# A change to a kernel

A Trainium2 kernel in raw Bass. Each change is traced through the code before it is run; then its result is given, and at the end why.

## The inputs

From the reference program:

~~~python
D_MODEL = 1024
BATCH = 1
SEQ = 256
DEPTH = 2
D_MIX = 2 * D_MODEL
SSD_WIDTH = D_MIX // 2
SSD_HEAD_DIM = 64
SSD_HEADS = SSD_WIDTH // SSD_HEAD_DIM
SSD_GROUPS = 2
SSD_STATE = 64
SSD_CONV = 4
SSD_CHUNK = 128
D_XBC = SSD_WIDTH + 2 * SSD_GROUPS * SSD_STATE
D_SSD_IN = SSD_WIDTH + D_XBC + SSD_HEADS
MLSTM_WIDTH = D_MIX // 4
MLSTM_HEAD_DIM = 128
MLSTM_HEADS = MLSTM_WIDTH // MLSTM_HEAD_DIM
MLSTM_CONV = 4
MLSTM_CHUNK = 128
D_MLSTM_IN = 2 * MLSTM_WIDTH + 2 * MLSTM_HEADS
RWKV_WIDTH = D_MIX // 4
RWKV_HEAD_DIM = 64
RWKV_HEADS = RWKV_WIDTH // RWKV_HEAD_DIM
RWKV_DECAY_RANK = 64
RWKV_AAA_RANK = 64
RWKV_GATE_RANK = 128
D_RWKV_IN = 3 * RWKV_WIDTH + RWKV_DECAY_RANK + RWKV_AAA_RANK + RWKV_GATE_RANK
D_IN = D_SSD_IN + D_MLSTM_IN + D_RWKV_IN
D_FF = 2816
FFN_HALF = 0.5
EPS = 1e-6
RWKV_GN_EPS = 64e-5
_first_inputs = first_inputs
_narrow_inputs = first_inputs
CTX_LEN = 256
GRID_W = 64
N_MIXERS = 2
FFN_DIM = 2816
N_FOURIER_GROUPS = 4
RET_HEADS = 4
N_MOD = 9
def setup_inputs(seed=0):
    out = dict(first_inputs(seed))
    for name, value in second_inputs(seed + 1).items():
        if name != "x":
            out[name + "_2"] = value
    return out
def setup_inputs(seed=0):
    import zlib
    import numpy as np
    out = dict(_drawn_inputs(seed))
    spreads = {}
    factors = {'ctx_2': 7.327,
     'c_ctx_2': 6.366,
     'ada_b_2': 8.0,
     'norm_g_2': 8.0,
     'final_g_2': 7.871,
     'four_b_2': 64.0,
     'ret_decay_2': 7.111}
    for name, (base, spread) in spreads.items():
        noise = np.random.default_rng([zlib.crc32(name.encode()), seed]).standard_normal(out[name].shape)
        drawn = base * np.exp(spread * noise) if base else spread * noise
        out[name] = jnp.asarray(drawn.astype(out[name].dtype))
    for name, factor in factors.items():
        out[name] = (out[name] * factor).astype(out[name].dtype)
    return out
~~~

## The kernel

This version passes the check below. Parts that the changes do not touch are left out, as marked.

~~~python
from contextlib import ExitStack
import numpy as np
import concourse.bass as bass
from concourse import mybir
F32 = mybir.dt.float32
F32R = mybir.dt.float32r
ALU = mybir.AluOpType
ACT = mybir.ActivationFunctionType
AX = mybir.AxisListType.X
P = 128
DECAY = float(np.exp(-0.5))
COLS1 = [("n1", 8), ("nm", 8), ("n2", 8), ("cw", 56), ("cb", 14), ("sn", 8), ("mn", 4), ("mu", 14),
         ("w0", 4), ("a0", 4), ("kk", 4), ("ka", 4), ("rk", 4), ("lw", 4), ("lb", 4)]
# ... lines 14 to 20 stand in the diff
    def __init__(self, sem):
        self.sem, self.n, self.at, self.counting = sem, 0, {}, True
class Part:
    def __init__(self, line, who):
        self.line, self.who = line, who
    def mark(self, *key):
        line = self.line
        line.n += 1
        if line.counting:
            line.at[(self.who, *key)] = line.at[(self.who, "end")] = line.n
        return line.sem, 1
    def __getitem__(self, key):
        key = (self.who, *key) if isinstance(key, tuple) else (self.who, key)
        return self.line.sem, self.line.at.get(key, 1) if self.line.counting else self.line.at[key]
    def ran(self):
        return (self.who, "end") in self.line.at
class Loads:
    def __init__(self, sem, count=1):
        self.sem, self.all = sem, (sem, 16 * count)
    def mark(self):
        return self.sem, 16
# ... lines 42 to 46 left out
class Engine:
    def __init__(self, eng, chained):
        self.eng, self.chained, self.seen, self.before = eng or Counting(), chained, {}, None
        self.counting = eng is None
    def wait_ge(self, sem, n):
        if n > self.seen.get(sem.name, 0):
            self.seen[sem.name] = n
            if not self.counting:
                self.eng.wait_ge(sem, n)
    def __call__(self):
        if self.chained and self.before:
            self.wait_ge(*self.before)
        return self.eng
    def mark(self, part, *key):
        inc = part.mark(*key)
        self.before = part.line.sem, part.line.n
        return inc
# ... lines 64 to 79 left out
def half(c):
    return slice((c % 2) * 256, (c % 2) * 256 + 256)
class Map:
    def __init__(self, nc, at, over=""):
        self.nc, self.at, self.name = nc, at, over
    def take(self, name, *shape, dt=F32):
        t = self.nc.alloc_sbuf_tensor_at(self.name + name, [P, *shape], dt, offset=self.at)
        self.at += (4 * int(np.prod(shape)) + 31) // 32 * 32
        assert self.at <= END
        return t[tuple(ALL for _ in range(len(shape) + 1))]
    def over(self, name):
        return Map(self.nc, self.at, self.name + name)
    def split(self, name, *shape):
        return self.take(name + "_h", *shape, dt=F32R), self.take(name + "_l", *shape, dt=F32R)
class Core:
    def __init__(self, nc, A, ctx):
# ... lines 96 to 107 stand in the diff
        self.mask2 = m.take("mask2", 2, 128)
        self.scanm = m.take("scanm", 256)
        self.cols = m.take("cols", NCOLS)
        self.rows = m.take("rows", 120)
# ... lines 112 to 115 left out
        self.free, self.end = m.at, END
# ... lines 117 to 128 left out
        self.xa = [self.xt[:, t, :] for t in range(2)]
        self.ring = [Loads(self.sem(f"ring{i}")) for i in range(RAW)]
        self.wac, self.wdv = Part(self.line("w", "hi"), 0), Part(self.line("w", "lo"), 0)
    def sem(self, name):
        return self.ctx.enter_context(self.nc.semaphore("s_" + name))
    def line(self, kind, engine):
        key = f"{kind}_{engine}"
        if key not in self.lines:
            self.lines[key] = Line(self.sem(key))
        return self.lines[key]
    def area(self, his=2):
        return Map(self.nc, self.free + (8192 if his == 3 else 0))
    def col(self, l, name, i=0, n=1):
        at = l * NCOL1
        for nm, w in COLS1:
            if nm == name:
                break
# ... lines 146 to 164 stand in the diff
        self.hislot, last = [], {}
        self.early, self.late = [[] for _ in self.order], [[] for _ in self.order]
        first = 0
        for w, (s, n, r, width, pos) in enumerate(self.weights):
            h = min(range(s.his), key=lambda i: last.get(i, -1))
            before = last.get(h)
# ... lines 171 to 174 left out
            free = self.weights[before][4] if before is not None else -1
            first = max(first, free)
            assert free < pos and first <= pos
            (self.late if free == first else self.early)[first].append(w)
# ... lines 179 to 209 stand in the diff
        self.ada.reduced = 0
    def run(self, name, e, split=None):
        going = {}
        for pos, which in enumerate(self.order):
            s = self.stages[which]
            if which not in going:
                going[which] = {"pe": s.tensor, "ac": s.scalar, "dv": s.vector, "po": s.gpsimd}[name](e)
            for w in self.early[pos] if split else ():
                split(e, w)
            next(going[which], None)
# ... lines 220 to 231 stand in the diff
    def ready(self, p, n):
        w = self.mine[n]
        p.wait_ge(*self.K.wdv[w])
        return self.K.high(w), self.K.low(w)
    def tensor(self, p):
        for _ in range(self.phases):
            yield
    scalar = vector = gpsimd = tensor
class Setup(Stage):
    def __init__(self, K):
        super().__init__(K, "set", "set")
        self.loads, self.late = Loads(K.sem("const"), 4), Loads(K.sem("late"), 2)
    def sync(self, sp):
        K, A = self.K, self.K.A
        sp().dma_start(K.xt, A["x"].rearrange("o (t p) d -> p (o t) d", p=P)).then_inc(*self.loads.mark())
        sp().dma_start(K.msk, A["c_msk"]).then_inc(*self.loads.mark())
        sp().dma_start(K.cols, A["c_cols"]).then_inc(*self.loads.mark())
        sp().dma_start(K.rows, A["c_rows"].broadcast_to([P, 120])).then_inc(*self.loads.mark())
# ... lines 250 to 253 left out
        K, A = self.K, self.K.A
# ... lines 255 to 259 left out
    def vector(self, v):
        v().memset(self.K.st[:, 500:501], -0.5).then_inc(*v.mark(self.dv, "half"))
        v.wait_ge(*self.loads.all)
        yield
    def gpsimd(self, g):
        g.wait_ge(*self.dv["half"])
        yield
class Ada(Stage):
    phases = 2 * 2 * 18 * 2 + 1
    def __init__(self, K, setup):
        super().__init__(K, "ada", "ada")
        self.setup, self.reduced = setup, 0
        for i in range(72):
            l, t, h = i // 36, i // 2 % 18, i % 2
            self.tiles[2 * i] = [(K.A["ada_w_2"][l, t, h], 2048)]
        self.banks = []
    def vector(self, v):
        K, acc = self.K, self.K.acc
# ... lines 278 to 284 stand in the diff
                if h == 0 and k == 0 and t:
                    self.bias(v, t - 1)
                v.wait_ge(*K.landed(self.mine[i]))
                for n in range(2):
                    s = K.sil[:, 4 * h + k, n:n + 1]
                    key = ("tile", i) if (k, n) == (3, 1) else ("sum", i, k, n)
                    if h == 0 and k == 0:
                        v().tensor_scalar(acc[:, n, :], w[:, k, :], s, None,
                                          ALU.mult).then_inc(*v.mark(self.dv, *key))
                    else:
                        v().scalar_tensor_tensor(out=acc[:, n, :], in0=w[:, k, :], scalar=s, in1=acc[:, n, :],
                                                 op0=ALU.mult, op1=ALU.add).then_inc(*v.mark(self.dv, *key))
# ... lines 297 to 300 left out
        K, l, c = self.K, t // 18, 4 * (t % 18)
# ... lines 302 to 306 left out
        K = self.K
# ... lines 308 to 329 left out
class Norm(Stage):
    def __init__(self, K, who, after, rows, hs, m, scale, bias=None, mod=None):
        super().__init__(K, "norm", who, after)
        self.rows, self.hs, self.scale, self.bias, self.mod = rows, hs, scale, bias, mod
        self.xs, self.o = m.take(who + "xs", len(rows), 1024), m.take(who + "no", 3, 512)
        n = len(rows)
        self.pairs = [[(c, 0), (c + 1, 0)] for c in range(0, 8, 2)] if n == 2 else [[(c, 0), (c, 1)] for c in range(8)]
    def ready(self, e, c):
        e.wait_ge(*self.dv["lo", c * len(self.pairs) // 8])
# ... lines 339 to 345 left out
        K = self.K
# ... lines 347 to 358 left out
    def scalar(self, a):
        K = self.K
# ... lines 361 to 366 left out
        for j, pair in enumerate(self.pairs):
            c, s = pair[1]
            a.wait_ge(*self.pe["tr", j, 1])
            if j >= 3:
                a.wait_ge(*self.dv["lo", j - 3])
# ... lines 372 to 375 left out
            else:
                a().activation(o, i, ACT.Copy, scale=self.scale(c, s)).then_inc(*a.mark(self.ac, "e", j))
            a.wait_ge(*self.dv["e", j])
            a().activation(self.hs[0][self.part(j)], self.out(j), ACT.Copy).then_inc(*a.mark(self.ac, "hi", j))
        yield
    def vector(self, v):
        K = self.K
# ... lines 383 to 402 left out
        K, at = self.K, 8 * (3 * j + 1)
# ... lines 404 to 406 left out
    def low(self, v, j):
        v.wait_ge(*self.ac["hi", j])
        v().tensor_tensor(self.hs[1][self.part(j)], self.out(j), self.hs[0][self.part(j)].bitcast(F32),
                          ALU.subtract).then_inc(*v.mark(self.dv, "lo", j))
# ... lines 411 to 416 left out
        g().tensor_tensor(r, r, self.K.st[:, 500:501].broadcast_to([P, n]), ALU.pow).then_inc(*g.mark(self.po, "r"))
        yield
# ... lines 419 to 431 stand in the diff
            for m in range(4):
                c = 8 * (3 * self.j + 2) + 4 * q + m
# ... lines 434 to 443 stand in the diff
            for m in range(4):
                x = mm(p, b[:, m * 128:(m + 1) * 128], self.K.ones, self.dg[:, m, :])
            x.then_inc(*p.mark(self.pe, "sum", i))
# ... lines 447 to 465 stand in the diff
        if h:
            x = self.rows[t][:, c]
            v().tensor_tensor(x, x, o, ALU.add).then_inc(*v.mark(s.dv, "add", k, t))
    def gpsimd(self, g, s, k, t, n):
        g.wait_ge(*s.dv["out", k, t, 0])
        x = self.rows[t][:, 0:512]
        g().tensor_tensor(x, x, self.rot[:, 0, :], ALU.add).then_inc(*g.mark(s.po, "add", n))
class Half:
    gates = None
    def __init__(self, rows):
        self.rows = rows
# ... lines 477 to 482 left out
def back_tiles(down, first, count):
    return [(down[(first + q) * 128:(first + q + min(2, count - q)) * 128, :].rearrange("(c p) n -> p c n", p=P),
             min(2, count - q) * 1024) for q in range(0, count, 2)]
class Ffn(Stage):
# ... lines 487 to 493 stand in the diff
        self.groups = []
        for k, count in enumerate(parts):
            for i in range(count):
                self.tiles[ph] = [(gu[j + i], 2048)]
                ph, n = ph + 1, n + 1
            tiles = back_tiles(down, j, count)
# ... lines 500 to 508 left out
        self.phases = ph
# ... lines 510 to 513 left out
        at = 4 * (k % 2) + 2 * (j % 2)
# ... lines 515 to 521 left out
    def tensor(self, p):
        K, nt, N, hs, hf = self.K, self.nt, 128 * self.nt, self.norm.hs, self.hf
        self.enter(p)
        n, J = 0, 0
        for k, count in enumerate(self.parts):
# ... lines 527 to 542 left out
                n, J = n + 1, J + 1
                yield
# ... lines 545 to 551 stand in the diff
                parts = []
                for i in group:
                    wh, wl = (w.rearrange("p (c n) -> p c n", n=1024) for w in self.ready(p, n + i - group[0]))
                    parts += [(2 * i + c, wh[:, c, :], wl[:, c, :]) for c in range(min(2, count - 2 * i))]
# ... lines 556 to 560 left out
                for at, ((j, wh, wl), t) in enumerate(order):
                    p.wait_ge(*self.dv["lo", J - count + j])
# ... lines 563 to 577 left out
    def scalar(self, a):
        N = 128 * self.nt
        self.enter(a)
        n, J = 0, 0
        for k, count in enumerate(self.parts):
            for j in range(count):
                s = self.rot[:, J % 3, :]
                gate, _ = self.pair(k, J)
                a.wait_ge(*self.pe["tile", n])
                if J >= 3:
                    a.wait_ge(*self.dv["lo", J - 3])
                a().activation(s, gate, ACT.Silu).then_inc(*a.mark(self.ac, "silu", J))
                a.wait_ge(*self.dv["mul", J])
                if k:
                    a.wait_ge(*self.backed(k - 1, self.nt - 1, 1))
                a().activation(self.hf[0][:, j, 0:N], s, ACT.Copy).then_inc(*a.mark(self.ac, "hi", J))
# ... lines 594 to 598 left out
    def vector(self, v):
        N = 128 * self.nt
        self.enter(v)
        J = 0
        for k, count in enumerate(self.parts):
            for j in range(count):
                s = self.rot[:, J % 3, :]
                _, up = self.pair(k, J)
# ... lines 607 to 609 left out
                v().tensor_tensor(self.hf[1][:, j, 0:N], s, self.hf[0][:, j, 0:N].bitcast(F32),
                                  ALU.subtract).then_inc(*v.mark(self.dv, "lo", J))
# ... lines 612 to 622 left out
        for k, count in enumerate(self.parts):
# ... lines 624 to 630 left out
class RowNorm(Stage):
    def __init__(self, K, who, after, gain, junk, src, result=None, ctx=None):
        super().__init__(K, "rows", who, after)
        self.gain, self.junk, self.src, self.result, self.ctx = gain, junk, src, result, ctx
        self.loaded, self.stored = Loads(K.sem(who + "_gain"), 2 if ctx is not None else 1), Loads(K.sem(who + "_out"))
    def scalar(self, a):
        K = self.K
        self.enter(a)
        a().dma_start(self.gain, self.src.unsqueeze(0).broadcast_to([P, 1024])).then_inc(*self.loaded.mark())
# ... lines 640 to 653 left out
        K = self.K
# ... lines 655 to 661 left out
    def store(self, sp):
        sp.wait_ge(*self.dv["x", 1])
        sp().dma_start(self.result.rearrange("o (t p) d -> p (o t) d", p=P), self.K.xt).then_inc(*self.stored.mark())
        sp.wait_ge(*self.stored.all)
class Mixer:
    def __init__(self, K, l):
        who = f"m{l}"
# ... lines 669 to 672 left out
        self.yT = m.take(who + "yT", 16, 256)
        out = m.over(who + "out")
        self.ys = out.split("ys", 16, 256)
# ... lines 676 to 695 left out
        self.S = scan.take("S", 4, 4, 64)
# ... lines 697 to 706 left out
        self.sm = Loads(K.sem(f"small{l}"), 6)
def project_t(s, p, hx, norm, q, n, bank):
    wh, wl = (w.rearrange("p (k n) -> p k n", k=8) for w in s.ready(p, n))
    for m in range(2):
        for k in range(8):
            norm.ready(p, k)
            c = slice(m * 128, (m + 1) * 128)
            x = mm3(p, bank[:, m * 256:(m + 1) * 256], wh[:, k, c], wl[:, k, c], hx[0][:, k, :], hx[1][:, k, :],
# ... lines 715 to 721 stand in the diff
        for q in range(7):
            self.tiles[q] = [(K.A["w_in_t"][l, q], 2048)]
# ... lines 724 to 731 left out
        K, A, l, small = self.K, self.K.A, self.l, self.M.small
# ... lines 733 to 747 left out
        K, us = self.K, self.M.us
# ... lines 749 to 759 left out
class Prep(Stage):
    def __init__(self, K, l, M, proj):
        super().__init__(K, "prep", f"prep{l}", [proj])
        self.l, self.M = l, M
        us = M.us
        self.r, self.k, self.v = us[:, 0:4, :], us[:, 4:8, :], us[:, 8:12, :]
        self.turns = [lambda c, T: M.KR[:, 2 * c + T, 0, :], lambda c, T: M.ab[:, c, T * 128:T * 128 + 128],
                      lambda c, T: self.k[:, c, T * 128:T * 128 + 128], lambda c, T: self.v[:, c, T * 128:T * 128 + 128]]
    def tensor(self, p):
        K, M, ps = self.K, self.M, self.K.ps
# ... lines 770 to 772 left out
        for c in range(4):
            mm(p, ps[c // 2][:, half(c)], K.bones, t1[:, c, :]).then_inc(*p.mark(self.pe, "ss", c))
# ... lines 775 to 782 left out
        for c in range(4):
            mm(p, ps[6 + c // 2][:, half(c)], K.bones, t1[:, c, :]).then_inc(*p.mark(self.pe, "rk", c))
        p.wait_ge(*self.dv["k"])
        for q, src in enumerate(self.turns):
            for T in range(2):
                n = 2 * q + T
                if n >= 6:
                    p.wait_ge(*(self.dv if T else self.ac)["turn", n - 6])
                for c in range(4):
                    x = p().transpose(ps[n % 6][:, c * 128:(c + 1) * 128], src(c, T), K.ident)
                x.then_inc(*p.mark(self.pe, "turn", n))
        yield
    def turned(self, n):
        M, (q, T), b = self.M, divmod(n, 2), self.K.ps[n % 6]
        return (M.KBV[:, T * 8:T * 8 + 8, 0:64], v64(b)) if q == 0 else ((M.bet, M.cht, M.vt)[q - 1][:, T, :], b[:, :])
    def scalar(self, a):
        K, M, l, ps = self.K, self.M, self.l, self.K.ps
# ... lines 800 to 818 left out
        a().activation(M.sgw, M.sgw, ACT.Exp, scale=-DECAY).then_inc(*a.mark(self.ac, "before"))
        a().activation(t2, M.cwb, ACT.Exp, scale=DECAY).then_inc(*a.mark(self.ac, "grow"))
        a.wait_ge(*self.dv["d4"])
        a().activation(t3, t3, ACT.Exp, scale=DECAY).then_inc(*a.mark(self.ac, "rest"))
        a().activation(M.Wc.rearrange("p c a -> p (c a)").unsqueeze(2), cw4[:, :, 63:64], ACT.Exp,
                       scale=-DECAY).then_inc(*a.mark(self.ac, "Wc"))
        a().activation(M.cwb, M.cwb, ACT.Exp, scale=-DECAY).then_inc(*a.mark(self.ac, "fall"))
# ... lines 826 to 831 left out
        K, M, l, ps = self.K, self.M, self.l, self.K.ps
# ... lines 833 to 879 left out
            v().tensor_copy(o, i).then_inc(*v.mark(D, "turn", n))
        yield
class Inv(Stage):
    phases = 14
    def __init__(self, K, l, M, prep):
        super().__init__(K, "inv", f"inv{l}", [prep])
        self.M = M
    def tensor(self, p):
        K, M, ps = self.K, self.M, self.K.ps
        E, D, A, G = self.pe, self.dv, self.ac, self.po
# ... lines 890 to 963 left out
        K, M, ps = self.K, self.M, self.K.ps
# ... lines 965 to 981 left out
        K, M, ps, D = self.K, self.M, self.K.ps, self.dv
# ... lines 983 to 1028 left out
        K, M, G = self.K, self.M, self.po
# ... lines 1030 to 1049 left out
class Scan(Stage):
    def __init__(self, K, l, M, inv):
        super().__init__(K, "scan", f"scan{l}", [inv])
        self.l, self.M = l, M
    def tensor(self, p):
        K, M, ps, E, D = self.K, self.M, self.K.ps, self.pe, self.dv
        S = M.S
# ... lines 1057 to 1101 left out
        M = self.M
# ... lines 1103 to 1113 left out
    def vector(self, v):
        K, M, l, ps, E, D = self.K, self.M, self.l, self.K.ps, self.pe, self.dv
        S = M.S
# ... lines 1117 to 1141 left out
        for q in range(2):
# ... lines 1143 to 1147 left out
            ys = M.yT[:, 12 + 2 * q:14 + 2 * q, :]
            v().tensor_tensor(ys, tmp, ys, ALU.add).then_inc(*v.mark(D, "skip", q))
# ... lines 1150 to 1156 stand in the diff
        for q in range(7):
            self.tiles[q] = [(K.A["w_in_t"][l, 7 + q], 2048)]
        for q in range(6):
            self.tiles[7 + q] = [(K.A["w_in_n"][l, q // 2, q % 2], 2048)]
        self.tiles[13] = [(K.A["w_in_s"][l], 192)]
    def tensor(self, p):
        K, M, ps, hx = self.K, self.M, self.K.ps, self.M.hx
# ... lines 1164 to 1190 left out
    def scalar(self, a):
        K, M, ps = self.K, self.M, self.K.ps
        self.enter(a)
        a.wait_ge(*self.dv["zero"])
        for q in range(7):
            a.wait_ge(*self.pe["tile", q])
            a().activation(M.uT[:, 2 * q:2 * q + 2, 3:259], v256(ps[q % 4]), ACT.Copy).then_inc(*a.mark(self.ac, "u", q))
# ... lines 1198 to 1214 left out
        for T in range(2):
            a().activation(M.dg[:, T, :], ps[T][:, 0:24], ACT.Copy).then_inc(*a.mark(self.ac, "dg", T))
        yield
    def vector(self, v):
        M = self.M
# ... lines 1220 to 1233 left out
    def conv(self, v, c):
        M, K = self.M, self.K
# ... lines 1236 to 1238 left out
        for k in range(1, 4):
            key = ("conv", c) if k == 3 else ("tap", c, k)
# ... lines 1241 to 1263 left out
        a().activation(t, t, ACT.Exp, scale=-1.0).then_inc(*a.mark(self.ac, "exp"))
        a().activation(t, t, ACT.Ln, bias=1.0).then_inc(*a.mark(self.ac, "ln"))
class Ssd(Turned):
    phases = 17
    def __init__(self, K, l, M, proj):
        super().__init__(K, "ssd", f"ssd{l}", [proj])
        self.l, self.M, self.proj = l, M, proj
        st = K.st
        self.dt, self.ad, self.acu, self.nac = (st[:, 64 + 32 * i:96 + 32 * i] for i in range(4))
        self.en, self.wd, self.xa1, self.nA = (st[:, 192 + 16 * i:208 + 16 * i] for i in range(4))
        self.gm, self.soft = st[:, 256:260], st[:, 440:472]
        self.groups = [M.yy[:, T, g * 512:(g + 1) * 512] for T in range(2) for g in range(2)]
    def tensor(self, p):
        K, M, ps, E, D, A = self.K, self.M, self.K.ps, self.pe, self.dv, self.ac
# ... lines 1278 to 1341 left out
        M = self.M
# ... lines 1343 to 1346 left out
        K, M, ps, E, D, A = self.K, self.M, self.K.ps, self.pe, self.dv, self.ac
# ... lines 1348 to 1385 left out
        K, M, ps, E, D, A = self.K, self.M, self.K.ps, self.pe, self.dv, self.ac
# ... lines 1387 to 1391 left out
        v().tensor_scalar(self.nA, self.nA, -1.0, None, ALU.mult).then_inc(*v.mark(D, "A"))
        v.wait_ge(*self.proj.ac["dg", 1])
        v().tensor_tensor(two(self.dt), M.dg[:, :, 0:16], bc(K.rows[:, R0:R0 + 16], 2), ALU.add).then_inc(*v.mark(D, "raw"))
# ... lines 1395 to 1420 left out
            v().tensor_tensor(x, x, bc(M.cb[:, g, T, :], 4), ALU.mult).then_inc(*v.mark(D, "M", n))
# ... lines 1422 to 1439 left out
    def segments(self, v, n):
        K, M, T, g, q = self.K, self.M, n // 4, n // 2 % 2, n % 2
# ... lines 1442 to 1444 left out
        for m in range(4):
            h = 16 * T + 8 * g + 4 * q + m
            key = ("dec", n) if m == 3 else ("seg", n, m)
# ... lines 1448 to 1451 left out
        M = self.M
# ... lines 1453 to 1459 left out
        K, M = self.K, self.M
# ... lines 1461 to 1463 left out
        for _ in range(5):
# ... lines 1465 to 1469 left out
        for _ in range(10):
# ... lines 1471 to 1476 left out
class Mlstm(Turned):
    phases = 23
    def __init__(self, K, l, M, proj):
        super().__init__(K, "ml", f"ml{l}", [proj])
        self.l, self.M, self.proj = l, M, proj
        rows = M.uT.rearrange("p a b -> p (a b)")
        part = lambda a, first, n: a[:, first:first + n].rearrange("p (a b) -> p a b", b=128)
        self.qT, self.kT = M.yT[:, 0:4, :], M.yT[:, 8:12, :]
        self.vt = M.yT[:, 4:8, :].rearrange("p a b -> p (a b)").rearrange("p (t a b) -> p t a b", t=2, b=128)
        self.Dm = [part(rows, 0, 512), part(rows, 512, 512)]
        self.Cs = part(rows, 1024, 512)
        self.hh = rows[:, 1536:2560].rearrange("p (a b) -> p a b", b=512)
        s8 = lambda i: K.st[:, 310 + 8 * i:318 + 8 * i]
        self.li, self.lf, self.bcu, self.mi, self.il, self.mt, self.wi, self.em, self.den, self.nl = (s8(i) for i in range(10))
        self.g8 = K.st[:, 390:406].rearrange("p (t h) -> p t h", t=2)
        self.bend, self.mpv, self.wend, self.t4 = (K.st[:, 406 + 4 * i:410 + 4 * i] for i in range(4))
        self.nmt, self.gm, self.soft = K.st[:, 422:430], K.st[:, 430:438], K.st[:, 472:480]
        self.rows = [self.hh[:, T, h * 128:(h + 1) * 128] for T in range(2) for h in range(4)]
    def tensor(self, p):
        K, M, ps, E, D, A = self.K, self.M, self.K.ps, self.pe, self.dv, self.ac
# ... lines 1497 to 1578 left out
        K, M, ps, E, D, A = self.K, self.M, self.K.ps, self.pe, self.dv, self.ac
# ... lines 1580 to 1588 left out
        a().activation(M.kt, v128(ps[4]), ACT.Copy, scale=sc).then_inc(*a.mark(A, "kt"))
# ... lines 1590 to 1630 left out
    def vector(self, v):
        K, M, ps, E, D, A = self.K, self.M, self.K.ps, self.pe, self.dv, self.ac
# ... lines 1633 to 1638 left out
        for _ in range(6):
# ... lines 1640 to 1643 left out
        v().tensor_scalar(two(lf), self.g8[:, :, 4:8], -1.0, None, ALU.mult).then_inc(*v.mark(D, "raw"))
# ... lines 1645 to 1710 left out
    def gpsimd(self, g):
        self.enter(g)
        for _ in range(21):
# ... lines 1714 to 1717 left out
                          ALU.pow).then_inc(*g.mark(self.po, "r"))
        yield
# ... lines 1720 to 1727 stand in the diff
            self.tiles[q] = tiles[q:q + 1] if q < 6 else tiles[6:8]
        self.last_of[6] = 7
    def tensor(self, p):
        K, ys = self.K, self.ys
        self.enter(p)
        n = 0
        for q in range(7):
# ... lines 1735 to 1740 left out
            for at, ((j, wh, wl), t) in enumerate(order):
                p.wait_ge(*self.dv["ys", j // 4])
# ... lines 1743 to 1752 left out
    def scalar(self, a):
        self.enter(a)
        for i in range(4):
            s = slice(4 * i, 4 * i + 4)
            a().activation(self.ys[0][:, s, :], self.yT[:, s, :], ACT.Copy).then_inc(*a.mark(self.ac, "ys", i))
        for _ in range(7):
            yield
    def vector(self, v):
        self.enter(v)
        for i in range(4):
            s = slice(4 * i, 4 * i + 4)
            v.wait_ge(*self.ac["ys", i])
            v().tensor_tensor(self.ys[1][:, s, :], self.yT[:, s, :], self.ys[0][:, s, :].bitcast(F32),
                              ALU.subtract).then_inc(*v.mark(self.dv, "ys", i))
# ... lines 1767 to 1773 left out
    def gpsimd(self, g):
        self.enter(g)
        for q in range(7):
            if q == 6:
                for t in range(2):
                    self.finish.gpsimd(g, self, 0, t, t)
            yield
class Whole(Half):
    def vector(self, v, s, k, t, h, bank, n):
# ... lines 1783 to 1789 stand in the diff
        self.row, self.d1, self.d2 = m.take("frow", 1024), m.take("fd1", 2, 512), m.take("fd2", 2, 512)
        self.rot, self.hT, self.Z = m.take("frot", 2, 256), m.take("fhT", 8, 256), m.take("fZ", 2, 4, 512)
        self.fs = m.split("fs", 8, 512)
        self.xs = self.Z.rearrange("p a b c -> p a (b c)")[:, :, 0:1024]
        self.loads = Loads(K.sem("four"), 3)
        for q, t in enumerate(back_tiles(K.A["four_w_2"][0], 0, 8)):
            self.tiles[2 + q] = [t]
# ... lines 1797 to 1801 left out
    def tensor(self, p):
        K, E = self.K, self.pe
        self.enter(p)
        K.ada.clear(p)
        for s in range(2):
            for i in range(24):
# ... lines 1808 to 1831 left out
                            x = mm(p, b[:, 0:256], self.Z[:, m, c // 2, o:o + 128], self.d2[:, m, h * 256:(h + 1) * 256],
                                   (m, h) == (0, 0), (m, h) == (1, 1))
# ... lines 1834 to 1840 stand in the diff
            for at, (jj, t) in enumerate(order):
                j, c = 2 * q + jj, slice(t * 128, (t + 1) * 128)
# ... lines 1843 to 1852 left out
    def scalar(self, a):
        K, E, A, l = self.K, self.pe, self.ac, self.l
# ... lines 1855 to 1858 left out
        for s in range(2):
# ... lines 1860 to 1871 left out
            for i in range(8, 16, 2):
                n, (t, g) = 24 * s + i, divmod(i - 8, 4)
                a.wait_ge(*E["use", n])
                a().activation(self.Z[:, t, g, :], self.bank(n)[:, :], ACT.Copy).then_inc(*a.mark(A, "e", n))
            for c in range(8):
                n = 24 * s + 16 + c
                a.wait_ge(*self.dv["e", n])
                a().activation(self.fs[0][:, c, s * 256:(s + 1) * 256], self.rot[:, c % 2, :],
                               ACT.Copy).then_inc(*a.mark(A, "hi", s, c))
            yield
        for _ in range(4):
            yield
    def vector(self, v):
        K, E, D, l = self.K, self.pe, self.dv, self.l
        self.enter(v)
        v.wait_ge(*K.ada.dv["mods", 18 * l + 17])
        for s in range(2):
# ... lines 1889 to 1903 left out
            for c in range(8):
# ... lines 1905 to 1909 left out
                v().tensor_tensor(self.fs[1][fs], o, self.fs[0][fs].bitcast(F32),
                                  ALU.subtract).then_inc(*v.mark(D, "lo", s, c))
# ... lines 1912 to 1919 left out
    def gpsimd(self, g):
# ... lines 1921 to 1927 left out
        for q in range(4):
            if q == 3:
                for t in range(4):
# ... lines 1931 to 1937 stand in the diff
        self.cs, self.cr, self.ex, self.Dc = (m.take("rcs", 2, 256), m.take("rcr", 2, 256), m.take("rex", 4),
                                              m.take("rDc", 4, 2, 256))
        self.qk, self.qr, self.t1 = (m.take(n, 2, 2, 256) for n in ("rqk", "rqr", "rt1"))
        self.kc, self.kfb = m.take("rkc", 2, 256), m.take("rkfb", 2, 2, 256)
        self.v, self.g, self.S = m.take("rv", 2, 2, 512), m.take("rg", 2, 512), m.take("rS", 2, 2, 512)
        self.MD, self.Mb = m.take("rMD", 2, 256), m.take("rMb", 2, 256)
        self.y = ct.rearrange("p a b -> p (a b)")[:, 0:1024].rearrange("p (a b) -> p a b", b=512)
        self.lg, self.dc = K.rows[:, 112:120], K.st[:, 280:284]
        self.mu, self.va = K.st[:, 284:286], K.st[:, 286:288]
        self.loads = Loads(K.sem("ret"), 4)
        for h in range(5):
            for i in range(6):
                n, ph = 6 * h + i, 6 * h + i if i < 2 or h == 4 else 2 + 6 * h + i - 2
                if n < 24:
                    self.tiles[n] = [(K.A["ret_w_in_2"][n // 2, n % 2], 2048)]
    def project(self, p, h, kh):
        K, hs = self.K, self.norm.hs
# ... lines 1955 to 1970 left out
    def tensor(self, p):
        K, ps, E, D, A, hs = self.K, self.K.ps, self.pe, self.dv, self.ac, self.norm.hs
# ... lines 1973 to 1976 left out
        for h in range(4):
            for vg in range(2):
                banks = (3, 4, 5, 6) if vg == 0 else (7, 3)
                for kh in range(2):
                    n = 6 * h + 2 + 2 * vg + kh
                    wh, wl = (w.rearrange("p (k n) -> p k n", k=4) for w in self.ready(p, n))
                    for t, b in enumerate(banks):
                        if kh == 0 and vg == 0 and h:
                            p.wait_ge(*(D["y", h - 1, 1], A["yT", h - 1, 0], A["yT", h - 1, 1], D["y", h - 1, 0])[t])
# ... lines 1986 to 2038 left out
        K, ps, E, D, A, C = self.K, self.K.ps, self.pe, self.dv, self.ac, self.K.A
# ... lines 2040 to 2088 left out
    def vector(self, v):
        K, ps, E, D, A = self.K, self.K.ps, self.pe, self.dv, self.ac
# ... lines 2091 to 2097 left out
        for h in range(4):
# ... lines 2099 to 2101 left out
            v().tensor_tensor(self.MD, self.MD, self.Mb, ALU.add).then_inc(*v.mark(D, "M", h))
            v.wait_ge(*A["kc", h])
            for m in range(2):
                for d in range(2):
                    key = ("kfb", h) if (m, d) == (1, 1) else ("kfb", h, m, d)
# ... lines 2107 to 2150 left out
def network(K):
    A, order, stages = K.A, K.order, K.stages
    filled = [0]
    def put(name, stage):
        stages[name] = stage
        return stage
    def run(name):
        order.append(name)
    def fill(n=1):
        for _ in range(n):
# ... lines 2161 to 2170 left out
    def ffn(name, gates=()):
        s = stages[name]
        gates = list(gates)
        for k, count in enumerate(s.parts):
            for j in range(count):
# ... lines 2176 to 2180 left out
                if gates:
                    run(gates.pop(0))
            for g in s.groups[k]:
                run(name)
# ... lines 2185 to 2197 stand in the diff
    def mixers(l, after):
        M = Mixer(K, l)
        norm = put(f"mixnorm{l}", Norm(K, f"mn{l}", after, K.xa, M.hx, M.norm, lambda c, s: K.col(l, "nm", c)))
        prw = put(f"prw{l}", ProjRw(K, l, M, norm))
        prep = put(f"prep{l}", Prep(K, l, M, prw))
        inv = put(f"inv{l}", Inv(K, l, M, prep))
        scan = put(f"scan{l}", Scan(K, l, M, inv))
# ... lines 2205 to 2211 stand in the diff
        for s in "smsmsmsmsmsmmsmsmmsmsmmsmsmmsmsmmsmsmmsm":
# ... lines 2213 to 2219 stand in the diff
        gb, dg, rot = m.take(name + "gb", nt // 2, 1024), m.take(name + "dg", 4, 128), m.take(name + "fin", 2, 512)
        norm = put(name + "norm", Norm(K, name + "n", after, rows[:nt], hs, m.over(name + "n"),
                                       lambda c, v: K.sct[:, c, v:v + 1],
                                       lambda c, v: K.mods[:, l, 24 * j + c, v:v + 1], (l, j)))
        gates = put(name + "gates", Gates(K, name + "g", [norm], l, j, nt // 2, 0.5, gb, dg, 6 if nt == 4 else 3))
        s = put(name, Ffn(K, name, norm, Gated(gates, rows, rot), A["ffn_gu_2"][l, j // 2], A["ffn_w_down_2"][l, j // 2],
                          parts, nt, m))
        assert m.at <= end
        run(name + "norm")
        ffn(name, [name + "gates"] * gates.phases)
        return [s]
    setup = put("set", Setup(K))
# ... lines 2232 to 2243 stand in the diff
    run("rows1")
    both = K.xa + [ct[:, t, :] for t in range(2)]
    after = half_ffn(0, 0, 4, [11, 11], both, [rows1], K.area(), end)
    m = K.area()
# ... lines 2248 to 2258 stand in the diff
    fill_to(36)
    after = half_ffn(1, 0, 4, [11, 11], both, after, K.area(), end)
    m = K.area()
    hs = m.split("reths", 8, 512)
    out = m.over("retout")
    yT = m.take("retyT", 16, 256)
# ... lines 2265 to 2283 stand in the diff
def build(nc, A, out):
    with ExitStack() as ctx:
        K = Core(nc, A, ctx)
        K.out = out
# ... lines 2288 to 2294 left out
        def _(eng):
            sp = Engine(eng, False)
# ... lines 2297 to 2300 left out
        def _(eng):
            program(K, "pe", eng)
        @block.scalar
        def _(eng):
            program(K, "ac", eng)
        @block.vector
        def _(eng):
            program(K, "dv", eng)
        @block.gpsimd
        def _(eng):
# ... lines 2311 to 2331 left out
    C, S = np.cos(ang), np.sin(ang)
# ... lines 2333 to 2348 left out
def layout(x):
    col = lambda a: np.ascontiguousarray(a).reshape(-1, 128).T
    d = {}
    def tiles(w, n):
# ... lines 2353 to 2404 left out
    arrays, A = {}, {}
# ... lines 2406 to 2408 left out
        A[name] = nc.dram_tensor("in_" + name, a.shape, mybir.dt.from_np(a.dtype), kind="ExternalInput").ap()
# ... lines 2410 to 2413 left out
~~~

## The check

Each version is built for the chip and then run in the instruction-level simulator with its race detector on. The run must end, and the outputs must be finite and agree with the reference within bounds. A version can fail by a data race, a semaphore race, a deadlock, NaN or inf, wrong values, a read of memory that it has not written, or a refusal by the build. The simulator fills memory that was never written with NaN and refuses most reads of bytes that still belong to an earlier tile.

## Change 1, to the kernel above

~~~diff
--- before.py
+++ after.py
@@ -14,7 +14,7 @@
 NCOL1 = sum(n for _, n in COLS1)
 NCOLS = 2 * NCOL1 + 2 * 24 + 2 * 72 + 16
 MASKS = ["ident", "tri", "ones", "negT", "neg", "bones", "l2", "l2t", "l4", "l8", "l16", "l32", "l64", "i2"]
-RAW = 5
+RAW = 8
 END = 229344
 ALL = slice(None)
 class Line:
@@ -96,12 +96,10 @@
         self.nc, self.A, self.ctx = nc, A, ctx
         self.lines, self.stages, self.order = {}, {}, []
         m = Map(nc, (nc.sbuf_base + 31) // 32 * 32)
-        at = m.at
-        self.raw = [m.take(f"raw{i}", 2048) for i in range(RAW)]
-        end = m.at
-        m.at = at
-        self.lo = [m.take(f"lo{i}", 2048, dt=F32R) for i in range(RAW)]
-        assert m.at == end
+        at = [m.at + 8192 * i for i in range(5)] + [END - 8192 * (2 + i) for i in range(RAW - 5)]
+        m.at = at[4] + 8192
+        self.raw = [Map(nc, at[i]).take(f"raw{i}", 2048) for i in range(RAW)]
+        self.lo = [Map(nc, at[i]).take(f"lo{i}", 2048, dt=F32R) for i in range(RAW)]
         self.hi = [m.take(f"hi{i}", 2048, dt=F32R) for i in range(2)]
         self.xt = m.take("xt", 2, 1024)
         self.msk = m.take("msk", len(MASKS), 128)
@@ -146,19 +144,24 @@
             at += w
         return self.cols[:, at + i:at + i + n]
     def plan(self):
-        phase, used = {}, []
+        phase, used, turn, count = {}, [], {}, [0] * RAW
         self.tiles, self.weights, self.phase = [], [], []
+        places = 5
         for pos, name in enumerate(self.order):
             s = self.stages[name]
             ph = phase.get(name, 0)
             phase[name] = ph + 1
             self.phase.append(ph)
+            places = s.places or places
             for src, width in s.tiles.get(ph, ()):
                 n = len(s.mine)
                 s.mine.append(len(self.weights) if s.his else len(self.tiles))
                 if s.his:
                     self.weights.append((s, n, len(self.tiles), width, pos))
-                self.tiles.append((src, width, s, n))
+                i = min(range(places), key=lambda i: turn.get(i, -1))
+                count[i] += 1
+                self.tiles.append((src, width, s, n, i, count[i], turn.get(i)))
+                turn[i] = len(self.tiles) - 1
             used.append(len(self.weights))
         for name, s in self.stages.items():
             assert phase.get(name, 0) == s.phases, (name, phase.get(name), s.phases)
@@ -179,31 +182,36 @@
     def released(self, s, n):
         return s.pe["tile", s.last_of.get(n, n)] if s.his else s.dv["tile", n]
     def landed(self, r):
-        return self.ring[r % RAW].sem, 16 * (r // RAW + 1)
+        _, _, _, _, i, count, _ = self.tiles[r]
+        return self.ring[i].sem, 16 * count
+    def place(self, r):
+        return self.tiles[r][4]
     def high(self, w):
         return self.hi[self.hislot[w][0]][:, 0:self.weights[w][3]]
     def low(self, w):
-        return self.lo[self.weights[w][2] % RAW][:, 0:self.weights[w][3]]
+        return self.lo[self.place(self.weights[w][2])][:, 0:self.weights[w][3]]
     def split_hi(self, a, w):
         s, n, r, width, _ = self.weights[w]
         before = self.hislot[w][1]
         a.wait_ge(*self.landed(r))
         if before is not None:
             a.wait_ge(*self.released(*self.weights[before][0:2]))
-        a().activation(self.high(w), self.raw[r % RAW][:, 0:width], ACT.Copy).then_inc(*a.mark(self.wac, w))
+        a().activation(self.high(w), self.raw[self.place(r)][:, 0:width], ACT.Copy).then_inc(*a.mark(self.wac, w))
     def split_lo(self, v, w):
         s, n, r, width, _ = self.weights[w]
         v.wait_ge(*self.wac[w])
-        v().tensor_tensor(self.low(w), self.raw[r % RAW][:, 0:width], self.high(w).bitcast(F32),
+        v().tensor_tensor(self.low(w), self.raw[self.place(r)][:, 0:width], self.high(w).bitcast(F32),
                           ALU.subtract).then_inc(*v.mark(self.wdv, w))
     def fetch(self, sp):
-        for r, (src, width, s, n) in enumerate(self.tiles):
-            if r >= RAW:
-                sp.wait_ge(*self.released(*self.tiles[r - RAW][2:4]))
-            dst = self.raw[r % RAW][:, 0:width]
+        for src, width, s, _, i, _, before in self.tiles:
+            if i >= 5:
+                s.enter(sp, s.since)
+            if before is not None:
+                sp.wait_ge(*self.released(*self.tiles[before][2:4]))
+            dst = self.raw[i][:, 0:width]
             if len(src.shape) == 3:
                 dst = dst.rearrange("p (c n) -> p c n", n=src.shape[2])
-            sp().dma_start(dst, src, max_dma_last_dim=16384).then_inc(*self.ring[r % RAW].mark())
+            sp().dma_start(dst, src, max_dma_last_dim=16384).then_inc(*self.ring[i].mark())
     def start_over(self):
         for line in self.lines.values():
             line.n, line.counting = 0, False
@@ -220,12 +228,12 @@
             for w in self.late[pos] if split else ():
                 split(e, w)
 class Stage:
-    phases, his = 1, 0
+    phases, his, places, since = 1, 0, 0, ()
     def __init__(self, K, kind, who, after=()):
         self.K, self.after, self.tiles, self.mine, self.last_of = K, after, {}, [], {}
         self.pe, self.ac, self.dv, self.po = (Part(K.line(kind, e), who) for e in ("pe", "act", "dve", "pool"))
-    def enter(self, e):
-        for s in self.after:
+    def enter(self, e, stages=None):
+        for s in self.after if stages is None else stages:
             for part in (s.pe, s.ac, s.dv, s.po):
                 if part.ran():
                     e.wait_ge(*part["end"])
@@ -278,7 +286,7 @@
         v.wait_ge(*self.setup.ac["sil"])
         for i in range(72):
             t, h = i // 2, i % 2
-            w = K.raw[self.mine[i] % RAW].rearrange("p (k n) -> p k n", k=4)
+            w = K.raw[K.place(self.mine[i])].rearrange("p (k n) -> p k n", k=4)
             for k in range(4):
                 if k % 2 == 0 and (i, k) != (0, 0):
                     yield
@@ -419,13 +427,13 @@
 class Gates(Stage):
     def __init__(self, K, who, after, l, j, n, half, gb, dg, bank):
         super().__init__(K, "gate", who, after)
-        self.l, self.j, self.phases, self.half = l, j, 2 * n, half
+        self.l, self.j, self.rows, self.phases, self.half = l, j, 2 * n, 2 * n + 1, half
         self.gb, self.dg, self.bank = gb, dg, bank
     def vector(self, v):
         K = self.K
         self.enter(v)
         v.wait_ge(*K.ada.dv["mods", 18 * self.l + 17])
-        for i in range(self.phases):
+        for i in range(self.rows):
             n, q = i // 2, i % 2
             if i:
                 v.wait_ge(*self.pe["sum", i - 1])
@@ -434,10 +442,12 @@
                 v().tensor_scalar(self.dg[:, m, :], K.ident, K.mods[:, self.l, c, n:n + 1], self.half, ALU.mult,
                                   ALU.mult).then_inc(*v.mark(self.dv, "dg", i, m))
             yield
+        yield
     def tensor(self, p):
         b = self.K.ps[self.bank]
         self.enter(p)
-        for i in range(self.phases):
+        yield
+        for i in range(self.rows):
             p.wait_ge(*self.dv["dg", i, 3])
             if i:
                 p.wait_ge(*self.ac["gb", i - 1])
@@ -447,19 +457,22 @@
             yield
     def scalar(self, a):
         self.enter(a)
-        for i in range(self.phases):
+        yield
+        for i in range(self.rows):
             n, q = i // 2, i % 2
             a.wait_ge(*self.pe["sum", i])
             a().activation(self.gb[:, n, q * 512:(q + 1) * 512], self.K.ps[self.bank][:, :],
                            ACT.Copy).then_inc(*a.mark(self.ac, "gb", i))
             yield
+    def done(self, e):
+        e.wait_ge(*self.ac["gb", self.rows - 1])
 class Gated:
     def __init__(self, gates, rows, rot):
         self.gates, self.rows, self.rot = gates, rows, rot
     def vector(self, v, s, k, t, h, bank, n):
         c = slice(h * 512, (h + 1) * 512)
         o = self.rot[:, h, :]
-        v.wait_ge(*self.gates.ac["gb", self.gates.phases - 1])
+        self.gates.done(v)
         if h == 0 and n:
             v.wait_ge(*s.po["add", n - 1])
         v().tensor_tensor(o, bank[:, :], self.gates.gb[:, t // 2, c], ALU.mult).then_inc(*v.mark(s.dv, "out", k, t, h))
@@ -487,7 +500,7 @@
     def __init__(self, K, who, norm, finish, gu, down, parts, nt, m):
         super().__init__(K, "ffn", who, [norm])
         self.norm, self.finish, self.parts, self.nt = norm, finish, parts, nt
-        self.his = 3 if nt == 2 else 2
+        self.his, self.places = (3, 8) if nt == 2 else (2, 7)
         self.rot = m.take(who + "rot", 3, 128 * nt)
         self.hf = m.split(who + "hf", max(parts), 128 * nt)
         ph, j, n = 0, 0, 0
@@ -545,7 +558,7 @@
             if nt == 4:
                 K.ada.clear(p)
             if self.finish.gates:
-                p.wait_ge(*self.finish.gates.ac["gb", self.finish.gates.phases - 1])
+                self.finish.gates.done(p)
             if nt == 4 and k:
                 p.wait_ge(*self.dv["out", k - 1, 3, 1])
             for group in self.groups[k]:
@@ -715,7 +728,7 @@
                     k == 0, k == 7)
     x.then_inc(*p.mark(s.pe, "tile", n))
 class ProjRw(Stage):
-    his, phases = 2, 7
+    his, phases, places = 2, 7, 5
     def __init__(self, K, l, M, norm):
         super().__init__(K, "prw", f"prw{l}", [norm])
         self.l, self.M, self.norm = l, M, norm
@@ -1150,7 +1163,7 @@
             v().tensor_tensor(ys, ys, v256(ps[2 * q + 1]), ALU.mult).then_inc(*v.mark(D, "ys", q))
         yield
 class ProjRest(Stage):
-    his, phases = 2, 14
+    his, phases, places = 2, 14, 5
     def __init__(self, K, l, M, norm, after):
         super().__init__(K, "prest", f"prest{l}", after)
         self.l, self.M, self.norm = l, M, norm
@@ -1720,8 +1733,9 @@
         yield
 class Out(Stage):
     his, phases = 2, 7
-    def __init__(self, K, who, after, src, yT, ys, finish):
+    def __init__(self, K, who, after, src, yT, ys, finish, places):
         super().__init__(K, "out", who, after)
+        self.places = places
         self.yT, self.ys, self.finish = yT, ys, finish
         tiles = back_tiles(src, 0, 16)
         for q in range(7):
@@ -1783,7 +1797,7 @@
         x = self.rows[t][:, h * 512:(h + 1) * 512]
         v().tensor_tensor(x, bank[:, :], x, ALU.add).then_inc(*v.mark(s.dv, "out", k, t, h))
 class Fourier(Stage):
-    his, phases = 2, 6
+    his, phases, places = 2, 6, 7
     def __init__(self, K, who, after, l, rows, finish, m):
         super().__init__(K, "four", who, after)
         self.l, self.rows, self.finish = l, rows, finish
@@ -1834,7 +1848,7 @@
                 x.then_inc(*p.mark(E, "use", n))
             yield
         p.wait_ge(*self.dv["lo", 1, 7])
-        p.wait_ge(*self.finish.gates.ac["gb", self.finish.gates.phases - 1])
+        self.finish.gates.done(p)
         for q in range(4):
             wh, wl = (w.rearrange("p (c n) -> p c n", n=1024) for w in self.ready(p, q))
             order = [(jj, t) for jj in range(2) for t in range(4)] if q < 3 else [(jj, t) for t in range(4) for jj in range(2)]
@@ -1931,7 +1945,7 @@
                     self.finish.gpsimd(g, self, 0, t, t)
             yield
 class Ret(Stage):
-    his, phases = 2, 26
+    his, phases, places = 2, 26, 6
     def __init__(self, K, who, norm, yT, ct, m):
         super().__init__(K, "ret", who, [norm])
         self.norm, self.yT = norm, yT
@@ -2185,13 +2199,15 @@
                 if s.nt == 2 and g[0] in (0, 5):
                     fill(2)
             fill_slot()
-    def first(l, which, after):
+    def first(l, which, after, since=()):
         name, gain = f"ffn{which}.{l}", "n1" if which == 1 else "n2"
         m = K.area(3)
         norm = put("norm" + name, Norm(K, f"f{which}{l}n", after, K.xa, m.split(name + "hs", 8, 256), m,
                                        lambda c, s: K.col(l, gain, c)))
         put(name, Ffn(K, f"f{which}{l}", norm, Half(K.xa), A[f"ffn{which}_w_gate_up"][l], A[f"ffn{which}_w_down"][l],
                       [22], 2, m))
+        stages[name].since = since
+        assert m.at <= K.end - 4 * 8192
         run("norm" + name)
         ffn(name)
         return [stages[name]]
@@ -2205,7 +2221,7 @@
         rest = put(f"rest{l}", ProjRest(K, l, M, norm, [scan]))
         ssd, ml = put(f"ssd{l}", Ssd(K, l, M, rest)), put(f"ml{l}", Mlstm(K, l, M, rest))
         ssd.ml = ml
-        out = put(f"out{l}", Out(K, f"out{l}", [ssd, ml], A["w_out"][l], M.yT, M.ys, Whole(K.xa)))
+        out = put(f"out{l}", Out(K, f"out{l}", [ssd, ml], A["w_out"][l], M.yT, M.ys, Whole(K.xa), 5))
         for s in (norm, prw, prep, inv, scan, rest):
             for _ in range(s.phases):
                 run({v: k for k, v in stages.items()}[s])
@@ -2213,7 +2229,7 @@
             run((f"ssd{l}" if s == "s" else f"ml{l}"))
         for _ in range(out.phases):
             run(f"out{l}")
-        return [out]
+        return [out], [ssd, ml]
     def half_ffn(l, j, nt, parts, rows, after, m, end):
         name = f"half{l}{j}"
         hs = m.split(name + "hs", 8, 128 * nt)
@@ -2232,12 +2248,11 @@
     K.setup, K.ada = setup, put("ada", Ada(K, setup))
     run("set")
     after = [setup]
-    end = K.end - 8192
-    ct = Map(K.nc, end).take("ct", 2, 1024)
+    end = K.end - 3 * 8192
+    ct = Map(K.nc, K.end - 8192).take("ct", 2, 1024)
     for l in range(2):
         after = first(l, 1, after)
-        after = mixers(l, after)
-        after = first(l, 2, after)
+        after = first(l, 2, *mixers(l, after))
     fill_to(18)
     m = K.area()
     rows1 = put("rows1", RowNorm(K, "rows1", after, m.take("fn", 1024), m.take("junk1", 1024), A["final_norm"], None, ct))
@@ -2248,11 +2263,12 @@
     gb, dg, rot = m.take("four_gb", 2, 1024), m.take("four_dg", 4, 128), m.take("four_fin", 2, 512)
     gates = put("fourgates", Gates(K, "fourg", after, 0, 1, 2, 1.0, gb, dg, 7))
     four = put("four", Fourier(K, "four", after, 0, both, Gated(gates, both, rot), m))
-    assert m.at <= end
+    assert m.at <= end, (m.at, end)
     for s in (0, 1):
         run("four")
         run("fourgates")
         run("fourgates")
+    run("fourgates")
     for _ in range(4):
         run("four")
     after = half_ffn(0, 2, 4, [11, 11], both, [four, gates], K.area(), end)
@@ -2265,19 +2281,20 @@
     norm = put("retnorm", Norm(K, "retn", after, both, hs, m.over("retn"), lambda c, v: K.sct[:, c, v:v + 1],
                                lambda c, v: K.mods[:, 1, 24 + c, v:v + 1], (1, 1)))
     ret = put("ret", Ret(K, "ret", norm, yT, ct, m))
-    assert m.at <= end
+    assert m.at <= end + 8192
     out.at += 16384
     ys, gb, dg, rot = out.split("ys", 16, 256), out.take("gb", 1, 1024), out.take("dg", 4, 128), out.take("fin", 2, 512)
     gates = put("retgates", Gates(K, "retg", [ret], 1, 1, 1, 1.0, gb, dg, 3))
-    rout = put("retout", Out(K, "retout", [ret], A["ret_w_out_2"][0], yT, ys, Gated(gates, K.xa, rot)))
+    rout = put("retout", Out(K, "retout", [ret], A["ret_w_out_2"][0], yT, ys, Gated(gates, K.xa, rot), 6))
     run("retnorm")
     for _ in range(ret.phases):
         run("ret")
     for q in range(7):
         run("retout")
-        if q < 2:
+        if q < 3:
             run("retgates")
-    after = half_ffn(1, 2, 2, [22], K.xa, [rout, gates], K.area(3), K.end)
+    after = half_ffn(1, 2, 2, [22], K.xa, [rout, gates], K.area(3), K.end - 4 * 8192)
+    after[0].since = [ret]
     m = K.area()
     K.final = put("rows2", RowNorm(K, "rows2", after, m.take("fg", 1024), m.take("junk2", 1024), A["final_g_2"], K.out))
     run("rows2")
~~~

### Trace

1. Hunks in order.
 - `RAW = 8`; `raw`/`lo` 0–4 stay at the base; 5, 6, 7 go to END-16384, END-24576, END-32768, 8192 bytes each; three more `ring` semaphores.
 - `plan`: each tile gets a place by least recent use, a per-place count and its previous occupant.
 - `landed`, `low`, `split_hi`, `split_lo`, `fetch` and `Ada.vector` use them; `fetch` adds `s.enter(sp, s.since)` for places of 5 and up.
 - `Stage`: `places`, `since`, an argument to `enter`.
 - `Gates`: one more phase; PE and ACT start one phase late; `done()` waits for the last `gb`.
 - `places`: Ffn 8 (nt 2) or 7 (nt 4), ProjRw, ProjRest and mixer Out 5, Fourier 7, Ret and its Out 6.
 - `network`: new limits, `since`, a third phase group for `fourgates` and `retgates`.

2. Addresses. END = 229344 is 32·7167, so places are aligned. Place 5 is [212960, 221152), place 6 [204768, 212960), place 7 [196576, 204768). `ct` is [221152, 229344), as before. They do not overlap each other. `m.at = at[4] + 8192` leaves `hi` where it was.

3. Limits against places. `first` asserts `m.at <= K.end - 4 * 8192` = 196576, the foot of place 7, with 8 places. Half FFN with nt 4 and Fourier end by 204768 with 7 places (0–6). Ret ends by `end + 8192` = 212960 with 6 places (0–5). The last half FFN uses 196576 with 8. Each stage's own buffers stay below the places its own tiles may take.

4. Do the buffers still fit? Printed takes up to `rows`: 40960 + 16384 + 8192 + 7168 + 1024 + 1024 + 2016 + 480 = 77248, plus the takes in the omitted lines 112–115 and `sbuf_base`. With `free` as that total, half FFN nt 4 needs 32768 + 8192 + 2048 + 4096 + 6144 + 45056 = 98304 above it, so `free` ≤ 106464. Ret needs 32768 + 16384 + 55328 = 104480, so `free` ≤ 108480. `first` needs 8192 + 16384 + 14336 + 3072 + 45056 = 87040, so `free` ≤ 109536. What `st`, `acc`, `mods` and the few small ones would need by use is about 7–8 KiB, giving some 85 KB plus the base; a base of 16 KiB gives about 101 KB. This fits, but base and omitted lines are not printed, so a small risk of refusal stays open.

5. Semaphore counts. `count[i]` goes up per tile in place i, and `landed` waits 16·count. First tile of place 5: 16; second: 32. Can two loads of one ring be in flight and fill each other's count? `fetch` waits `released(before)`, and the release (a PE tile or DVE tile mark) follows a split or read that waited for the earlier landing. One load per ring at a time. The Trainium skill advises one semaphore per in-flight slot; the rings keep to that.

6. Can the new placement stall SP? The chosen place is the least recent among n ≥ 5 places, so its occupant is older than n-1 other tiles: distance at least 5. The old code waited for `r - RAW` = r-5. So no release is awaited that is more recent than before, including at 8→5 and 7→6 transitions. This adds no cycle.

7. The `since` wait. First tiles of the second FFN: after `out`, places 5, 6, 7 were last used in the first FFN and are oldest, so tile 0 goes to a place ≥ 5 and SP waits for the ends of `ssd` and `ml`. Later fetches, Ada's included (whose `since` is empty), sit behind that wait on the SP queue. Could an engine need this tile before ssd ends? ffn2 weight 0 is split no earlier than the last Out weight, because `first = max(first, free)` is monotone; Out has 8 weights on two hi slots, and weight 7 waits on weight 5, at Out phase 5. That lies after every ssd/ml position. No deadlock. Out's own tiles are earlier in the list.

8. Is the mixer memory free at the end of `ssd` and `ml`? Out still uses `M.yT` and `M.ys`. `yT` is taken early and `ys` (32768 bytes) follows right behind it through `m.over`; with `free` near 101 KB these end around 170 KB or less if `hx` (16384) stands in front, below 196576. Other mixer buffers belong to stages that ssd/ml enter after (rest after scan, scan after inv). The omitted Mixer lines hide exact offsets.

9. Same question for the last half FFN with `since = [ret]`. `out` starts after `hs`; fin ends at free + 32768 + 16384 + 32768 + 4096 + 2048 + 4096 = free + 92160. This passes 196576 only for `free` > 104416; at the estimate it ends near 193 KB. Place 7 is least recent, so the first tile waits for `ret`.

10. Ada tiles in high places. Ada has `places` 0 and inherits 8 after the FFN. Could a tile sit half-read in place 7 while the mixer overwrites it? Ada reads k 0–1 in phase 2i and k 2–3 in phase 2i+1; `fill_slot` is not printed. But a tile straddling the mixers in the passing code would be awaited by SP five tiles later, at the latest inside the `prw` tiles, while its release came after the mixers: a deadlock. The passing code therefore has no straddle, and the fill order is not changed. Reads finished before `mixnorm` on the DVE queue precede its chained DVE marks, and the projection waits on `norm.dv["lo"]`.

11. 8→7 and 7→6 hand-overs. After `fill_to(18)`, place 7 may hold an Ada or FFN tile; half FFN buffers may reach it. `rows1` enters after the FFN, its DVE work follows Ada's, and the next norm enters after `rows1`. Place 6 before Ret: `fill_to(36)` precedes half_ffn(1,0), which precedes `retnorm`. Ordered.

12. Gates. Vector phase 0 writes dg 0; phase 1 waits `pe["sum", 0]`, which PE issues in its phase 1 after `dv["dg", 0, 3]`. PE phase 2 waits `ac["gb", 0]` from ACT phase 1. Last (rows = 4): vector phase 4 is empty, PE phase 4 gives sum 3, ACT gb 3. Phase counts: 5 or 3. half_ffn passes `gates.phases` entries to at most 22 tiles, popped well before the back pass; fourgates runs 2+2+1 = 5; retgates with n = 1 runs q < 3, three. The plan's phase assertion holds.

13. `done()` waits gb 3 (or 1). In Fourier the fifth gate position precedes the back phases, so ACT emits it first. In retout the gates finish by position 2, and `Gated.vector` is a finishing step. The gate bank has the same writers and semaphores as before, and every printed `gates.phases - 1` was replaced.

14. Names: `tiles` now has seven fields; `[2:4]` still gives stage and n; `weights[w][2]` is the tile index, taken before the append. Engine operands are unchanged in kind: DMA, ACT and DVE on SBUF.

15. Weighing. The riskiest new access is the DMA into place 5–7 while mixer or Ret buffers have just held those bytes; `s.enter(sp, s.since)` closes it, together with the least-recent choice that sends the first tile there. What stays open is the space sum with unprinted base, and the exact Mixer offsets. No failure follows from the printed lines; the forecast is a pass.

Verdict before the run: it passes the check (chance of passing: 80 in 100).

### Result

The version passed the check.

## Why change 1 passed

A near version failed with a data race:

~~~text
RaceCondition: Single-core race (core 0)
WRITE(rMb_282) without proper synchronization with prior op WRITE(raw6_55) that updates s_ring6 to 672, but this WRITE only waited on s_ring6 >= 656. The prior op is SDMA packets on HWDGE queue of SP (qSPDynamicHW) engines 0,1,2,3,4,5,6,7,8,9,10,11,12,13,14,15 (#396 on engine 0).
Prior Instruction I-1087 :  SP DMACopy out=[dt.float32@raw6_55_set:[[2048, 128], [1024, 2], [1, 1024]]] in=[dt.float32@in_ret_w_out_2_set:[[1024, 128], [131072, 2], [1, 1024]]] queue=qSPDynamicHW mode=Copy oob_is_err=True cce_op=AluOpType.bypass single_packet=False ant_dge_precooked=True  update:S[s_ring6]+=16
[cut]
~~~

From that version to this one:

~~~diff
--- before.py
+++ after.py
@@ -2286,5 +2286,5 @@
     ys, gb, dg, rot = out.split("ys", 16, 256), out.take("gb", 1, 1024), out.take("dg", 4, 128), out.take("fin", 2, 512)
     gates = put("retgates", Gates(K, "retg", [ret], 1, 1, 1, 1.0, gb, dg, 3))
-    rout = put("retout", Out(K, "retout", [ret], A["ret_w_out_2"][0], yT, ys, Gated(gates, K.xa, rot), 7))
+    rout = put("retout", Out(K, "retout", [ret], A["ret_w_out_2"][0], yT, ys, Gated(gates, K.xa, rot), 6))
     run("retnorm")
     for _ in range(ret.phases):
@@ -2295,4 +2295,5 @@
             run("retgates")
     after = half_ffn(1, 2, 2, [22], K.xa, [rout, gates], K.area(3), K.end - 4 * 8192)
+    after[0].since = [ret]
     m = K.area()
     K.final = put("rows2", RowNorm(K, "rows2", after, m.take("fg", 1024), m.take("junk2", 1024), A["final_g_2"], K.out))
~~~

The place most likely to break is the prefetch of weights into a place whose bytes `Ret` still uses. `Ret` may grow to `end + 8192` = 212960, which covers place 6, [204768, 212960). `rMb` is its last buffer. `fetch` holds SP only for `released(before)` of the place and, from place 5 up, for `s.enter(sp, s.since)`. With the default `since = ()` that second wait is empty.

In the near version the `retout` stage had 7 places. Its `in_ret_w_out_2` load went to `raw6` with no wait on `Ret`. The message shows this: the load takes `s_ring6` to 672 (42nd load), while the `rMb` write had waited only for 656 (41st).

Here `Out` gets 6, so it stays in places 0–5, and place 5 starts at 212960, where `Ret` must end. The next loads into places 6 and 7 belong to the last half FFN, and `after[0].since = [ret]` makes SP wait for `ret` to end first. What that second line prevents on its own is not run separately; the message ties only to the first.

The deciding rule comes from the code and the message: a load into a recycled place must be ordered after every earlier user of its bytes, not only after the ring's last tile.

On a chip. No chip run of this version is shown, and a pass in the simulator leaves that open.

The trace in hindsight. The forecast was right. For `retout`, step 1 has the 6 places and step 3 the limit of 212960, but step 3 compares a stage's tiles only with its own buffers, so no step checks the loads of `retout` against the buffers of `Ret`; steps 7 to 9 cover `since`. 

Step 4's doubt over space is settled by the build. The near run also bounds the estimate: `rMb` must reach past 204768, so `free` exceeds 100288, and half FFN holds it to 106464; about 101 KB fits. Step 9's case of `free` above 104416 is not pinned by that range.

Steps 4, 8, 10 and 11 rest partly on left-out lines: `sbuf_base` and lines of `Core`, the Mixer offsets, `fill_slot`, and the `RowNorm` vector code. Step 10 infers the fill order from the earlier version passing.

To carry over. When prefetch slots reuse memory that other stages also use, check for each stage that the places its loads may take do not overlap the buffers still live, or that the DMA issuer waits for the end of the stage that uses those bytes.
